# A change to a kernel

A Trainium2 kernel in Tile for eight cores. Each change is traced through the code before it is run; then its result is given, and at the end why.

## The inputs

From the reference program:

~~~python
D_MODEL = 1024
BATCH = 1
SEQ = 256
DEPTH = 2
POOL_WINDOWS = (2, 4, 8, 16)
N_POOL_GROUPS = 4
POOL_GROUP_DIM = 64
POOL_WIDTH = N_POOL_GROUPS * POOL_GROUP_DIM
DIFF_HEADS = 6
DIFF_HEAD_DIM = 64
DIFF_V_DIM = 2 * DIFF_HEAD_DIM
DIFF_QK = 2 * DIFF_HEADS * DIFF_HEAD_DIM
DIFF_WIDTH = DIFF_HEADS * DIFF_V_DIM
DIFF_QBLOCK = 128
CONV_CH = 256
CONV_WIDTH = 31
MOBA_HEADS = 6
MOBA_HEAD_DIM = 128
MOBA_WIDTH = MOBA_HEADS * MOBA_HEAD_DIM
MOBA_BLOCK = 256
MOBA_TOPK = 3
MOBA_QCHUNK = 16
MIX_WIDTH = POOL_WIDTH + DIFF_WIDTH
AB_IN = POOL_WIDTH + 2 * DIFF_QK + DIFF_WIDTH
CD_IN = 2 * CONV_CH + 3 * MOBA_WIDTH
D_FF = -(-8 * D_MODEL // (3 * 256)) * 256
N_AB = (DEPTH + 1) // 2
N_CD = DEPTH // 2
EPS = 1e-6
NEG = -1e30
kernel_name = "hybrid_pool_diffattn_conformer_moba_trunk"
_drawn_inputs = setup_float32
def setup_float32(seed: int = 0) -> dict:
    key = jax.random.key(0)
    ks = jax.random.split(key, 20)
    f32 = jnp.float32
    def nrm(k, shape, s):
        return jax.random.normal(k, shape, f32) * s
    return {
        "x": nrm(ks[0], (BATCH, SEQ, D_MODEL), 1.0),
        "norm_mix_g": 1.0 + nrm(ks[1], (DEPTH, D_MODEL), 0.02),
        "norm_ffn_g": 1.0 + nrm(ks[2], (DEPTH, D_MODEL), 0.02),
        "norm_final_g": 1.0 + nrm(ks[3], (D_MODEL,), 0.02),
        "ab_w_in": nrm(ks[4], (N_AB, D_MODEL, AB_IN), D_MODEL ** -0.5),
        "ab_w_out": nrm(ks[5], (N_AB, MIX_WIDTH, D_MODEL), MIX_WIDTH ** -0.5),
        "pool_w": nrm(ks[6], (N_AB, N_POOL_GROUPS, POOL_GROUP_DIM, POOL_GROUP_DIM), POOL_GROUP_DIM ** -0.5),
        "pool_scale": 1.0 + nrm(ks[7], (N_AB, POOL_WIDTH), 0.02),
        "diff_lambda": nrm(ks[8], (N_AB, 4, DIFF_HEAD_DIM), 0.1),
        "diff_subln_g": 1.0 + nrm(ks[9], (N_AB, DIFF_V_DIM), 0.02),
        "cd_w_in": nrm(ks[10], (N_CD, D_MODEL, CD_IN), D_MODEL ** -0.5),
        "cd_w_out": nrm(ks[11], (N_CD, MIX_WIDTH, D_MODEL), MIX_WIDTH ** -0.5),
        "conv_w": nrm(ks[12], (N_CD, CONV_WIDTH, CONV_CH), CONV_WIDTH ** -0.5),
        "conv_b": nrm(ks[13], (N_CD, CONV_CH), 0.02),
        "conv_ln_g": 1.0 + nrm(ks[14], (N_CD, CONV_CH), 0.02),
        "conv_ln_b": nrm(ks[15], (N_CD, CONV_CH), 0.02),
        "ffn_w_gate": nrm(ks[16], (DEPTH, D_MODEL, D_FF), D_MODEL ** -0.5),
        "ffn_w_up": nrm(ks[17], (DEPTH, D_MODEL, D_FF), D_MODEL ** -0.5),
        "ffn_w_down": nrm(ks[18], (DEPTH, D_FF, D_MODEL), D_FF ** -0.5),
    }
def setup_float32(seed=0):
    import zlib
    import numpy as np
    out = dict(_drawn_inputs(seed))
    spreads = {}
    factors = {'norm_ffn_g': 3.253,
     'norm_final_g': 3.013,
     'pool_scale': 7.182,
     'diff_subln_g': 3.933,
     'conv_b': 5.781,
     'conv_ln_g': 8.0,
     'conv_ln_b': 8.0}
    for name, (base, spread) in spreads.items():
        noise = np.random.default_rng([zlib.crc32(name.encode()), seed]).standard_normal(out[name].shape)
        drawn = base * np.exp(spread * noise) if base else spread * noise
        out[name] = __import__('jax').numpy.asarray(drawn.astype(out[name].dtype))
    for name, factor in factors.items():
        out[name] = (out[name] * factor).astype(out[name].dtype)
    return out
def setup_inputs():
    return {k: jnp.asarray(v).astype(jnp.bfloat16) for k, v in setup_float32(0).items()}
~~~

## The kernel

This version passes the check below.

~~~python
import numpy as np
import ml_dtypes
import concourse.bass as bass
from concourse import mybir
AF = mybir.ActivationFunctionType
ALU = mybir.AluOpType
AX = mybir.AxisListType
BF = mybir.dt.bfloat16
F32 = mybir.dt.float32
ALL = ("core_a", "core_b", "hbm")
EPS = 1e-6
WINDOWS = (2, 4, 8, 16)
def input_shard_spec():
    return {
        "ab_w_out": (None, None, ALL),
        "cd_w_out": (None, None, ALL),
        "ffn_w_gate": (None, None, ALL),
        "ffn_w_up": (None, None, ALL),
        "ffn_w_down": (None, ALL, None),
    }
def _bf(a):
    return np.ascontiguousarray(a.astype(ml_dtypes.bfloat16))
def _consts():
    i = np.arange(128)
    ident = np.eye(128, dtype=np.float32)
    mask = np.where(i[None, :] <= i[:, None], 0.0, -1e30).astype(np.float32)
    c1 = _bf(np.concatenate([ident, mask], axis=1))
    bands = []
    s, t = i[:, None], i[None, :]
    for w in WINDOWS:
        inside = ((t - s) >= 0) & ((t - s) < w)
        first = np.where(inside, 1.0 / np.minimum(t + 1, w), 0.0) - ident
        own = np.where(inside, 1.0 / w, 0.0) - ident
        prev = np.where((t + 128 - s) < w, 1.0 / w, 0.0)
        bands += [first, own, prev]
    cband = _bf(np.concatenate(bands, axis=1))
    wide = np.zeros((128, 15 * 128), np.float32)
    wide[:, 7 * 128:8 * 128] = ident
    sel = np.zeros((128, 8, 128), np.float32)
    for p in range(128):
        for c in range(8):
            sel[p, c, (p % 16) * 8 + c] = 1.0
    same = (i[:, None] // 8 == i[None, :] // 8).astype(np.float32)
    spread = (np.arange(8)[:, None] == (i[None, :] % 8)).astype(np.float32)
    return dict(c1=c1, cband=cband, wide=_bf(wide), sel=_bf(sel.reshape(128, 1024)),
                same=np.ascontiguousarray(same), spread=_bf(spread))
def kernel(tc, ins, outs):
    nc = tc.nc
    groups = [list(range(8))]
    pid = nc.partition_id()
    cst = {k: nc.inline_tensor(v, name="cst_" + k) for k, v in _consts().items()}
    x = ins["x"][0]
    out = outs[0][0]
    from contextlib import ExitStack
    with ExitStack() as es:
        pool = es.enter_context(tc.sbuf_pool(name="sbuf", bufs=1))
        wk = es.enter_context(tc.sbuf_pool(name="work", bufs=2))
        pa = es.enter_context(tc.psum_pool(name="pacc", bufs=4))
        pt = es.enter_context(tc.psum_pool(name="ptr", bufs=2))
        ps = es.enter_context(tc.psum_pool(name="pst", bufs=2))
        names = ["y0", "h0", "r0", "n0", "y1", "h1"]
        land = {(n, X): pool.tile([128, 8, 128], BF, name=f"l_{n}_{X}") for n in names for X in (0, 1)}
        for X in (0, 1):
            land["r1", X] = pool.tile([128, 1024], BF, name=f"l_r1_{X}")
            land["o", X] = pool.tile([128, 8, 128], BF, name=f"l_o_{X}")
        xt = [pool.tile([128, 1024], BF, name=f"x{X}") for X in (0, 1)]
        for X in (0, 1):
            nc.sync.dma_start(out=xt[X][:], in_=x[X * 128:(X + 1) * 128, :])
        for n in ("h0", "n0", "h1"):
            for X in (0, 1):
                land[n + "s", X] = pool.tile([128, 8, 1], F32, name=f"l_{n}s_{X}")
        keys = list(land)
        with tc.collective(replica_groups=groups, shared_outs=[land[k][:] for k in keys], sems=len(keys)) as cc:
            sem = dict(zip(keys, cc.sems))
            def prog(role):
                _role(nc, tc, cc, sem, land, pool, wk, pa, pt, ps, ins, cst, xt, x, out, pid, role)
            with tc.If(pid == 0) as c0:
                prog(0)
            with c0.Else():
                with tc.If(pid == 1) as c1:
                    prog(1)
                with c1.Else():
                    prog(2)
def _role(nc, tc, cc, sem, land, pool, wk, pa, pt, ps, ins, cst, xt, x, out, pid, role):
    attn = role == 2
    mm = nc.tensor.matmul
    act = nc.scalar.activation
    V = nc.vector
    nc.scalar.preload_act_table_set("exp_and_others")
    def sb(shape, dtype, name):
        return pool.tile(shape, dtype, name=f"{name}")
    def tmp(shape, dtype, tag):
        return wk.tile(shape, dtype, name=tag)
    def acc(n=512):
        return pa.tile([128, n], F32, name="acc")
    def tr(n=1024):
        return pt.tile([128, n], BF, name="tr")
    def small(n=512):
        return ps.tile([128, n], F32, name="st")
    c1 = sb([128, 256], BF, "c1")
    nc.scalar.dma_start(out=c1[:], in_=cst["c1"][:, :])
    ident, mask = c1[:, 0:128], c1[:, 128:256]
    nv = 12 if attn else 82
    vr = sb([128, 128], BF, "vr")
    def own(src):
        return src[:, bass.ds(pid * 128, 128)] if attn else src[:, role * 128:(role + 1) * 128]
    nc.scalar.dma_start(out=vr[0:8, :], in_=ins["norm_mix_g"][0].rearrange("(k p) -> k p", p=128))
    nc.scalar.dma_start(out=vr[8:9, :], in_=own(ins["norm_ffn_g"][0:1, :]))
    nc.scalar.dma_start(out=vr[9:10, :], in_=own(ins["norm_mix_g"][1:2, :]))
    nc.scalar.dma_start(out=vr[10:11, :], in_=own(ins["norm_ffn_g"][1:2, :]))
    nc.scalar.dma_start(out=vr[11:12, :], in_=ins["diff_subln_g"][:, :])
    if not attn:
        for r0, n in ((12, "pool_scale"), (14, "conv_b"), (16, "conv_ln_g"), (18, "conv_ln_b")):
            nc.scalar.dma_start(out=vr[r0:r0 + 2, :], in_=ins[n][:, :].rearrange("a (k p) -> (a k) p", p=128))
        nc.scalar.dma_start(out=vr[20:82, :], in_=ins["conv_w"][0].rearrange("a (k p) -> (a k) p", p=128))
    def wload(eng, name, src, k=8):
        f = src.shape[1]
        t = sb([128, k, f], BF, name)
        for k0 in range(0, k, 4):
            eng.dma_start(out=t[:, k0:k0 + 4, :], in_=src[k0 * 128:(k0 + 4) * 128, :].rearrange("(k p) f -> p k f", p=128))
        return t
    w0, w1 = ins["ab_w_in"][0], ins["cd_w_in"][0]
    def load_qkv(name, w, base):
        t = sb([128, 8, 384], BF, name)
        v = w[:, base:base + 2304].rearrange("(k p) (j c) -> p k j c", p=128, j=3)
        for k in range(0, 8, 2):
            for j in range(3):
                nc.sync.dma_start(out=t[:, k:k + 2, j * 128:(j + 1) * 128],
                                  in_=w[k * 128:(k + 2) * 128, bass.ds(pid * 128 + (base + j * 768 - 256), 128)].rearrange("(k p) f -> p k f", p=128))
        return t
    if attn:
        win0 = load_qkv("win0", w0, 256)
    else:
        win0 = wload(nc.sync, "win0", w0[:, role * 128:(role + 1) * 128])
    xc = sb([128, 2, 128], BF, "xc")
    xcol = x[:, bass.ds(pid * 128, 128)] if attn else x[:, role * 128:(role + 1) * 128]
    nc.sync.dma_start(out=xc[:], in_=xcol.rearrange("(k p) f -> p k f", p=128))
    if attn:
        lam_r = sb([128, 256], BF, "lam_r")
        nc.scalar.dma_start(out=lam_r[:], in_=ins["diff_lambda"][:, :, :].rearrange("a b c -> a (b c)").partition_broadcast(128)
                            if False else ins["diff_lambda"][0].flatten().partition_broadcast(128))
    else:
        bands = sb([128, 2, 3, 128], BF, "bands")
        nc.scalar.dma_start(out=bands[:], in_=cst["cband"][:, role * 768:(role + 1) * 768].rearrange("p (g k t) -> p g k t", g=2, k=3))
        pw = sb([128, 128], BF, "pw")
        nc.gpsimd.memset(pw[:], 0.0)
        for g in (0, 1):
            nc.scalar.dma_start(out=pw[g * 64:(g + 1) * 64, g * 64:(g + 1) * 64], in_=ins["pool_w"][0, 2 * role + g])
    wo0 = wload(nc.sync, "wo0", ins["ab_w_out"][0])
    wg, wu, wd = [None, None], [None, None], [None, None]
    def load_ffn(l):
        wg[l] = wload(nc.sync, f"wg{l}", ins["ffn_w_gate"][l])
        wu[l] = wload(nc.sync, f"wu{l}", ins["ffn_w_up"][l])
        d = ins["ffn_w_down"][l]
        t = sb([128, 3, 1024], BF, f"wd{l}")
        for k0 in (0, 1):
            nc.sync.dma_start(out=t[:, k0, :], in_=d[k0 * 128:(k0 + 1) * 128, :])
        nc.sync.dma_start(out=t[0:96, 2, :], in_=d[256:352, :])
        wd[l] = t
    load_ffn(0)
    if attn:
        win1 = load_qkv("win1", w1, 512)
    else:
        win1 = wload(nc.sync, "win1", w1[:, 0:512])
    wo1 = wload(nc.sync, "wo1", ins["cd_w_out"][0])
    load_ffn(1)
    er = sb([128, 1024], BF, "er")
    wide = cst["wide"]
    nc.sync.dma_start(out=er[:], in_=wide[:, bass.ds(896 - pid * 128, 1024)] if attn else wide[:, 896 - role * 128:1920 - role * 128])
    sel = sb([128, 8, 128], BF, "sel")
    nc.sync.dma_start(out=sel[:], in_=cst["sel"][:, :].rearrange("p (c m) -> p c m", c=8))
    same = sb([128, 128], F32, "same")
    nc.sync.dma_start(out=same[:], in_=cst["same"][:, :])
    spread = sb([8, 128], BF, "spread")
    nc.sync.dma_start(out=spread[:], in_=cst["spread"][:, :])
    g8 = sb([8, 128], BF, "g8")
    nc.sync.dma_start(out=g8[:], in_=ins["norm_final_g"][:].rearrange("(c f) -> c f", f=128))
    ones = sb([128, 128], BF, "ones")
    V.memset(ones[:], 1.0)
    vp = tr()
    nc.tensor.transpose(vp[:, 0:nv], vr[0:nv, :], ident[0:nv, 0:nv])
    vec = sb([128, 84], F32, "vec")
    V.tensor_copy(vec[:, 0:nv], vp[:, 0:nv])
    if attn:
        gsub = sb([128, 1], F32, "gsub")
        V.tensor_scalar(gsub[:], vec[:, 11:12], 0.8, None, op0=ALU.mult)
        lp = sb([128, 2, 64], F32, "lp")
        lr = lam_r[:].rearrange("p (a b c) -> p a b c", a=2, b=2)
        V.tensor_tensor(lp[:], lr[:, :, 0, :], lr[:, :, 1, :], op=ALU.mult)
        ls = sb([128, 2], F32, "ls")
        V.tensor_reduce(ls[:], lp[:], axis=AX.X, op=ALU.add)
        le = sb([128, 2], F32, "le")
        act(le[:], ls[:], AF.Exp)
        nlam = sb([128, 1], F32, "nlam")
        V.scalar_tensor_tensor(nlam[:], le[:, 1:2], -0.2, le[:, 0:1], op0=ALU.add, op1=ALU.subtract)
    h = [sb([128, 128], F32, f"h{X}") for X in (0, 1)]
    xcp = tr()
    for X in (0, 1):
        nc.tensor.transpose(xcp[:, X * 128:(X + 1) * 128], xc[:, X, :], ident)
    for X in (0, 1):
        V.tensor_copy(h[X][:], xcp[:, X * 128:(X + 1) * 128])
    def send(key, src, **pat):
        inc = cc.remote_dma_broadcast_einops(land[key][:], src, remote_sem=sem[key], **pat)
        cc.wait_inc(sem[key], inc, acquire=[land[key][:]])
    def gather(n, X, src):
        send((n, X), src, repeat="R p f -> S p R f")
    mhalf = sb([128, 1], F32, "mhalf")
    V.memset(mhalf[:], -0.5)
    def rsqrt(ss, scale, tag):
        m = tmp([128, 1], F32, tag + "m")
        V.tensor_scalar(m[:], ss, scale, EPS, op0=ALU.mult, op1=ALU.add)
        r = tmp([128, 1], F32, tag + "r")
        nc.gpsimd.tensor_tensor(r[:], m[:], mhalf[:], op=ALU.pow)
        return r
    hgp = {}
    def prescale(X, col):
        t = sb([128, 128], F32, f"hgp{col}{X}")
        V.tensor_scalar(t[:], h[X][:], vec[:, col:col + 1], None, op0=ALU.mult)
        hgp[X] = t
    def publish(n, X, p, col):
        hn = sb([128, 128], F32, f"h_{n}{X}")
        V.tensor_tensor(hn[:], p, h[X][:], op=ALU.add)
        hg = sb([128, 128], BF, f"hg_{n}{X}")
        V.scalar_tensor_tensor(hg[:], p, vec[:, col:col + 1], hgp[X][:], op0=ALU.mult, op1=ALU.add)
        gather(n, X, hg[:])
        sq = tmp([128, 128], BF, "sq")
        act(sq[:], hn[:], AF.Square)
        ss = small()
        mm(ss[:, 0:1], sq[:], ones[:, 0:1], start=True, stop=True)
        st = sb([128, 1], F32, f"st_{n}{X}")
        V.tensor_copy(st[:], ss[:, 0:1])
        gather(n + "s", X, st[:])
        h[X] = hn
    def token_rstd(n, X):
        ss = tmp([128, 1], F32, "tss")
        V.tensor_reduce(ss[:], land[n + "s", X][:].rearrange("p r b -> p (r b)"), axis=AX.X, op=ALU.add)
        return rsqrt(ss[:], 1.0 / 1024, "t")
    kT, vS = [None, None], [None, None]
    qz = [None, None]
    if attn:
        for X in (0, 1):
            qz[X] = sb([128, 2, 128], BF, f"qz{X}")
            V.memset(qz[X][:], 0.0)
    def qkv(X, src, win, rstd, qscale, l):
        p = acc()
        for k in range(8):
            mm(p[:, 0:384], src[:, k, :], win[:, k, :], start=(k == 0), stop=(k == 7))
        q = tmp([128, 256], BF, "qk")
        V.tensor_scalar(q[:], p[:, 0:256], rstd[:], None, op0=ALU.mult)
        v = sb([128, 128], BF, f"v{l}{X}")
        act(v[:], p[:, 256:384], AF.Copy, scale=rstd[:])
        t = tr()
        for j in (0, 1):
            nc.tensor.transpose(t[:, j * 128:(j + 1) * 128], q[:, j * 128:(j + 1) * 128], ident)
        qT = sb([128, 128], BF, f"qT{l}{X}")
        k_ = sb([128, 128], BF, f"kT{l}{X}")
        V.tensor_copy(k_[:], t[:, 128:256])
        kT[X], vS[X] = k_, v
        if l == 1:
            act(qT[:], t[:, 0:128], AF.Copy, scale=qscale)
            return [qT[:]]
        for u in (0, 1):
            rows = slice(u * 64, (u + 1) * 64)
            act(qz[X][rows, u, :], t[rows, 0:128], AF.Copy, scale=qscale)
        return [qz[X][:, u, :] for u in (0, 1)]
    def softmax(X, qT, subs):
        nk = 128 * (X + 1)
        s = acc()
        sv = s[:, 0:subs * nk].rearrange("p (s k) -> p s k", s=subs)
        for u in range(subs):
            for kt in range(X + 1):
                o = sv[:, u, kt * 128:(kt + 1) * 128]
                mm(o, qT[u], kT[kt][:], start=True, stop=(kt != X))
                if kt == X:
                    mm(o, ident, mask, start=False, stop=True)
        nm = tmp([128, subs], F32, f"nm{subs}")
        V.tensor_reduce(nm[:], sv, axis=AX.X, op=ALU.max, negate=True)
        P = tmp([128, subs, nk], BF, f"P{subs}{X}")
        sm = tmp([128, subs], F32, f"sm{subs}")
        for u in range(subs):
            act(P[:, u, :], sv[:, u, :], AF.Exp, bias=nm[:, u:u + 1], accum_out=sm[:, u:u + 1])
        ri = tmp([128, subs], F32, f"ri{subs}")
        V.reciprocal(ri[:], sm[:])
        return P, ri
    def transposed(a, n, tag):
        t = tr()
        for j in range(n):
            nc.tensor.transpose(t[:, j * 128:(j + 1) * 128], a[:, j * 128:(j + 1) * 128], ident)
        o = tmp([128, n, 128], BF, tag)
        V.tensor_copy(o[:].rearrange("p a b -> p (a b)"), t[:, 0:n * 128])
        return o
    xT = [None, None]
    def l0_pre(X):
        sq = tmp([128, 1024], BF, "xsq")
        ss = tmp([128, 1], F32, "xss")
        act(sq[:], xt[X][:], AF.Square, accum_out=ss[:])
        r = rsqrt(ss[:], 1.0 / 1024, "x")
        t = tr()
        for k in range(8):
            nc.tensor.transpose(t[:, k * 128:(k + 1) * 128], xt[X][:, k * 128:(k + 1) * 128], ident)
        xT[X] = sb([128, 8, 128], BF, f"xT{X}")
        V.tensor_tensor(xT[X][:], t[:].rearrange("p (k t) -> p k t", k=8),
                        vec[:, 0:8].unsqueeze(2).to_broadcast([128, 8, 128]), op=ALU.mult)
        return r
    def l0_attn(X):
        r = l0_pre(X)
        qT = qkv(X, xT[X], win0, r, 0.125, 0)
        P, ri = softmax(X, qT, 2)
        nk = 128 * (X + 1)
        r1 = tmp([128, 1], F32, "r1n")
        V.tensor_tensor(r1[:], ri[:, 1:2], nlam[:], op=ALU.mult)
        t1 = tmp([128, nk], BF, f"t1{X}")
        V.tensor_scalar(t1[:], P[:, 1, :], r1[:], None, op0=ALU.mult)
        a = tmp([128, nk], BF, f"a{X}")
        V.scalar_tensor_tensor(a[:], P[:, 0, :], ri[:, 0:1], t1[:], op0=ALU.mult, op1=ALU.add)
        aT = transposed(a, X + 1, f"aT{X}")
        o = small()
        for kt in range(X + 1):
            mm(o[:, 0:128], aT[:, kt, :], vS[kt][:], start=(kt == 0), stop=(kt == X))
        sq = tmp([128, 128], BF, "osq")
        ss = tmp([128, 1], F32, "oss")
        act(sq[:], o[:, 0:128], AF.Square, accum_out=ss[:])
        rr = rsqrt(ss[:], 1.0 / 128, "o")
        y = tmp([128, 128], BF, "y")
        V.tensor_scalar(y[:], o[:, 0:128], rr[:], None, op0=ALU.mult)
        t = tr()
        nc.tensor.transpose(t[:, 0:128], y[:], ident)
        yT = sb([128, 128], BF, f"yT0{X}")
        V.tensor_scalar(yT[:], t[:, 0:128], gsub[:], None, op0=ALU.mult)
        gather("y0", X, yT[:])
    uS = [None, None]
    def l0_pool(X):
        r = l0_pre(X)
        p = acc()
        for k in range(8):
            mm(p[:, 0:128], xT[X][:, k, :], win0[:, k, :], start=(k == 0), stop=(k == 7))
        u = sb([128, 128], BF, f"u{X}")
        V.tensor_scalar(u[:], p[:, 0:128], r[:], None, op0=ALU.mult)
        uS[X] = u
        dT = small()
        for g in (0, 1):
            cols = slice(g * 64, (g + 1) * 64)
            if X == 0:
                mm(dT[cols, 0:128], uS[0][:, cols], bands[:, g, 0, :], start=True, stop=True)
            else:
                mm(dT[cols, 0:128], uS[0][:, cols], bands[:, g, 2, :], start=True, stop=False)
                mm(dT[cols, 0:128], uS[1][:, cols], bands[:, g, 1, :], start=False, stop=True)
        d = tmp([128, 128], BF, "dT")
        V.tensor_copy(d[:], dT[:, 0:128])
        yp = small()
        mm(yp[:, 0:128], pw[:], d[:], start=True, stop=True)
        yT = sb([128, 128], BF, f"yT0{X}")
        sc = vec[:, 12 + role:13 + role]
        V.tensor_scalar(yT[:], yp[:, 0:128], sc, None, op0=ALU.mult)
        gather("y0", X, yT[:])
    hb = {}
    def out_proj(X, l):
        Y = land[f"y{l}", X]
        p = small()
        w = wo0 if l == 0 else wo1
        for k in range(8):
            if l == 1 and k < 2:
                rhs = Y[:, 0:2, k * 64:(k + 1) * 64]
                o = p[:, 0:128].rearrange("p (a b) -> p a b", a=2)
            else:
                rhs, o = Y[:, k, :], p[:, 0:128]
            mm(o, w[:, k, :], rhs, start=(k == 0), stop=(k == 7))
        publish(f"h{l}", X, p[:, 0:128], 8 if l == 0 else 10)
        if l == 0:
            prescale(X, 9)
        else:
            hb[X] = sb([128, 128], BF, f"hb{X}")
            act(hb[X][:], h[X][:], AF.Copy)
    def ffn(X, l):
        H = land[f"h{l}", X]
        r = token_rstd(f"h{l}", X)
        rh = tmp([128, 1], F32, "rh")
        V.tensor_scalar(rh[:], r[:], 0.5, None, op0=ALU.mult)
        r2 = tmp([128, 1], F32, "r2")
        V.tensor_tensor(r2[:], r[:], rh[:], op=ALU.mult)
        g, u = acc(), acc()
        for k in range(8):
            mm(g[:, 0:352], H[:, k, :], wg[l][:, k, :], start=(k == 0), stop=(k == 7))
        for k in range(8):
            mm(u[:, 0:352], H[:, k, :], wu[l][:, k, :], start=(k == 0), stop=(k == 7))
        a = tmp([128, 352], BF, "fa")
        th = tmp([128, 352], BF, "fth")
        act(th[:], g[:, 0:352], AF.Tanh, scale=rh[:])
        gs = tmp([128, 352], BF, "fgs")
        V.tensor_scalar(gs[:], g[:, 0:352], r2[:], None, op0=ALU.mult)
        w = tmp([128, 352], BF, "fw")
        V.scalar_tensor_tensor(w[:], th[:], 1.0, gs[:], op0=ALU.add, op1=ALU.mult)
        V.tensor_tensor(a[:], u[:, 0:352], w[:], op=ALU.mult)
        t = tr()
        for j in (0, 1):
            nc.tensor.transpose(t[:, j * 128:(j + 1) * 128], a[:, j * 128:(j + 1) * 128], ident)
        nc.tensor.transpose(t[0:96, 256:384], a[:, 256:352], ident)
        aT = tmp([128, 3, 128], BF, "faT")
        V.tensor_copy(aT[:, 0:2, :].rearrange("p a b -> p (a b)"), t[:, 0:256])
        V.tensor_copy(aT[0:96, 2, :], t[0:96, 256:384])
        kk = [128, 128, 96]
        part = sb([128, 8, 128], BF, f"part{l}{X}")
        if l == 0:
            for half in (0, 1):
                p = acc()
                for dt in range(4):
                    c = (half * 4 + dt) * 128
                    for j in range(3):
                        mm(p[:, dt * 128:(dt + 1) * 128], wd[l][0:kk[j], j, c:c + 128], aT[0:kk[j], j, :],
                           start=(j == 0), stop=(j == 2))
                dst = part[:, half * 4:half * 4 + 4, :].rearrange("p a b -> p (a b)")
                if half == 0:
                    act(dst, p[:], AF.Copy)
                else:
                    V.tensor_copy(dst, p[:])
            send(("r0", X), part[:], rearrange="R p S f -> S p R f")
        else:
            pf = part[:].rearrange("p a b -> p (a b)")
            for half in (0, 1):
                p = acc()
                c = slice(half * 512, half * 512 + 512)
                mm(p[:], hb[X][:], er[:, c], start=True, stop=False)
                for j in range(3):
                    mm(p[:], aT[0:kk[j], j, :], wd[l][0:kk[j], j, c], start=False, stop=(j == 2))
                if half == 0:
                    act(pf[:, c], p[:], AF.Copy)
                else:
                    V.tensor_copy(pf[:, c], p[:])
            send(("r1", X), pf, rearrange="R (S t) f -> S (R t) f")
    def reduce0(X):
        R = land["r0", X]
        p = small()
        for k in range(8):
            mm(p[:, 0:128], ident, R[:, k, :], start=(k == 0), stop=(k == 7))
        publish("n0", X, p[:, 0:128], 9)
        prescale(X, 10)
    def l1_attn(X):
        H = land["n0", X]
        r = token_rstd("n0", X)
        qT = qkv(X, H, win1, r, 128 ** -0.5, 1)
        P, ri = softmax(X, qT, 1)
        nk = 128 * (X + 1)
        a = tmp([128, nk], BF, f"a{X}")
        V.tensor_scalar(a[:], P[:, 0, :], ri[:], None, op0=ALU.mult)
        aT = transposed(a, X + 1, f"aT{X}")
        o = small()
        for kt in range(X + 1):
            mm(o[:, 0:128], vS[kt][:], aT[:, kt, :], start=(kt == 0), stop=(kt == X))
        yT = sb([128, 128], BF, f"yT1{X}")
        V.tensor_copy(yT[:], o[:, 0:128])
        gather("y1", X, yT[:])
    def l1_conv(X):
        t0 = X * 128 + role * 64
        lo = max(t0 - 30, 0)
        n, pad = t0 + 64 - lo, 30 - (t0 - lo)
        segs = []
        pos = lo
        while pos < t0 + 64:
            hx = pos // 128
            end = min((hx + 1) * 128, t0 + 64)
            segs.append((hx, pos - hx * 128, end - pos, pos - lo))
            pos = end
        pr = [acc(), acc()]
        for hx, s, m, o in segs:
            H = land["n0", hx]
            for c in (2, 3, 0, 1):
                for k in range(8):
                    mm(pr[c // 2][:, (c % 2) * 94 + o:(c % 2) * 94 + o + m], win1[:, k, c * 128:(c + 1) * 128],
                       H[:, k, s:s + m], start=(k == 0), stop=(k == 7))
        r = token_rstd("n0", X)
        dr = tmp([128, 128], F32, "cdr")
        V.tensor_scalar(dr[:], ident, r[:], None, op0=ALU.mult)
        rp = small()
        mm(rp[:, 0:128], onesf[:], dr[:], start=True, stop=True)
        act(Rall[:, X * 128:(X + 1) * 128], rp[:, 0:128], AF.Copy)
        Rb = Rall[:, lo:lo + n].unsqueeze(1).to_broadcast([128, 2, n])
        uv = pr[0][:, 0:188].rearrange("p (c t) -> p c t", c=2)[:, :, 0:n]
        bv = pr[1][:, 0:188].rearrange("p (c t) -> p c t", c=2)[:, :, 0:n]
        br = tmp([128, 2, 94], F32, "cbr")
        V.tensor_tensor(br[:, :, 0:n], bv, Rb, op=ALU.mult)
        e = tmp([128, 2, 94], F32, "ce")
        act(e[:, :, 0:n], br[:, :, 0:n], AF.Tanh, scale=0.5)
        ur = tmp([128, 2, 94], F32, "cur")
        V.tensor_tensor(ur[:, :, 0:n], uv, Rb, op=ALU.mult)
        hg = tmp([128, 2, 94], BF, "chg")
        if pad:
            V.memset(hg[:, :, 0:pad], 0.0)
        for c in (0, 1):
            V.scalar_tensor_tensor(hg[:, c, pad:94], e[:, c, 0:n], 1.0, ur[:, c, 0:n], op0=ALU.add, op1=ALU.mult)
        cp = acc()
        for c in (0, 1):
            for j in range(31):
                mm(cp[:, c * 64:(c + 1) * 64], diag[:, j, c, :], hg[:, c, j:j + 64], start=(j == 0), stop=(j == 30))
        cb = tmp([128, 2, 64], BF, "cb")
        act(cb[:, 0, :], cp[:, 0:64], AF.Identity, bias=vec[:, 14:15])
        V.tensor_scalar(cb[:, 1, :], cp[:, 64:128], vec[:, 15:16], None, op0=ALU.add)
        dp = acc()
        for c in (0, 1):
            for c2 in (c, 1 - c):
                mm(dp[:, c * 64:(c + 1) * 64], centre[:, 0 if c2 == c else 1, :], cb[:, c2, :], start=(c2 == c), stop=(c2 != c))
        dq = tmp([128, 2, 64], BF, "cdq")
        act(dq[:].rearrange("p a b -> p (a b)"), dp[:, 0:128], AF.Square)
        va = small()
        for c in (0, 1):
            mm(va[0:64, 0:1], dq[:, c, :], ones[:, 0:1], start=(c == 0), stop=(c == 1))
        vm = tmp([64, 1], F32, "cvm")
        V.tensor_scalar(vm[:], va[0:64, 0:1], 1.0 / 256, EPS, op0=ALU.mult, op1=ALU.add)
        rs = tmp([64, 1], F32, "crs")
        nc.gpsimd.tensor_tensor(rs[:], vm[:], mhalf[0:64, :], op=ALU.pow)
        ds = tmp([64, 64], F32, "cds")
        V.tensor_scalar(ds[:], ident[0:64, 0:64], rs[:], None, op0=ALU.mult)
        rb = small()
        mm(rb[:, 0:64], onesf[0:64, :], ds[:], start=True, stop=True)
        rbs = tmp([128, 64], F32, "crbs")
        act(rbs[:], rb[:, 0:64], AF.Copy)
        z = tmp([128, 2, 64], F32, "cz")
        V.tensor_tensor(z[:], dp[:, 0:128].rearrange("p (c t) -> p c t", c=2), rbs[:].unsqueeze(1).to_broadcast([128, 2, 64]), op=ALU.mult)
        zh = tmp([128, 2, 64], F32, "czh")
        for c in (0, 1):
            V.tensor_scalar(zh[:, c, :], z[:, c, :], lnh[:, c:c + 1], lnh[:, 2 + c:3 + c], op0=ALU.mult, op1=ALU.add)
        tz = tmp([128, 2, 64], F32, "ctz")
        act(tz[:], zh[:], AF.Tanh)
        yT = sb([128, 128], BF, f"yT1{X}")
        fl = lambda t: t[:].rearrange("p a b -> p (a b)")
        V.scalar_tensor_tensor(yT[:], fl(tz), 1.0, fl(zh), op0=ALU.add, op1=ALU.mult)
        gather("y1", X, yT[:])
    def final(X):
        R = land["r1", X]
        p = small()
        for c in range(8):
            mm(p[:, 0:128], sel[:, c, :], R[:, c * 128:(c + 1) * 128], start=(c == 0), stop=(c == 7))
        sq = tmp([128, 128], F32, "zsq")
        ss = tmp([128, 1], F32, "zss")
        act(sq[:], p[:, 0:128], AF.Square, accum_out=ss[:])
        tot = small()
        mm(tot[:, 0:1], same[:], ss[:], start=True, stop=True)
        r = rsqrt(tot[:, 0:1], 1.0 / 1024, "z")
        o = sb([128, 128], BF, f"o{X}")
        V.scalar_tensor_tensor(o[:], p[:, 0:128], r[:], gf[:], op0=ALU.mult, op1=ALU.mult)
        gather("o", X, o[:])
        if role == 0:
            dst = out[X * 128:(X + 1) * 128, :].rearrange("(R t) (c f) -> (t c) R f", R=8, f=128) if False else \
                out[X * 128:(X + 1) * 128, :].flatten().rearrange("(R p f) -> p R f", R=8, p=128)
            nc.sync.dma_start(out=dst, in_=land["o", X][:])
    mixer0 = l0_attn if attn else l0_pool
    mixer1 = l1_attn if attn else l1_conv
    mixer0(0)
    mixer0(1)
    prescale(0, 8)
    prescale(1, 8)
    out_proj(0, 0)
    out_proj(1, 0)
    if not attn:
        diag = sb([128, 31, 2, 128], BF, "diag")
        wh = sb([128, 62], F32, "wh")
        V.tensor_scalar(wh[:], vec[:, 20:82], 0.5, None, op0=ALU.mult)
        for j in range(31):
            for c in (0, 1):
                V.tensor_scalar(diag[:, j, c, :], ident, wh[:, 2 * j + c:2 * j + c + 1], None, op0=ALU.mult)
        centre = sb([128, 2, 128], BF, "centre")
        V.memset(centre[:, 1, :], -1.0 / 256)
        V.tensor_scalar(centre[:, 0, :], ident, -1.0 / 256, None, op0=ALU.add)
        onesf = sb([128, 128], F32, "onesf")
        V.memset(onesf[:], 1.0)
        Rall = sb([128, 256], F32, "Rall")
        lnh = sb([128, 4], F32, "lnh")
        V.tensor_scalar(lnh[:], vec[:, 16:20], 0.5, None, op0=ALU.mult)
    ffn(0, 0)
    ffn(1, 0)
    gp = small()
    mm(gp[:, 0:128], spread[:], g8[:], start=True, stop=True)
    gf = sb([128, 128], F32, "gf")
    V.tensor_copy(gf[:], gp[:, 0:128])
    reduce0(0)
    reduce0(1)
    mixer1(0)
    mixer1(1)
    out_proj(0, 1)
    out_proj(1, 1)
    ffn(0, 1)
    ffn(1, 1)
    final(0)
    final(1)
~~~

## The check

Each version is built for the chip and then run in the instruction-level simulator with its race detector on. The run must end, and the outputs must be finite and agree with the reference within bounds. A version can fail by a data race, a semaphore race, a deadlock, NaN or inf, wrong values, a read of memory that it has not written, or a refusal by the build. The simulator fills memory that was never written with NaN and refuses most reads of bytes that still belong to an earlier tile. Tile gives a tile its slot at its first write; tiles of one tag take their slots in the order in which the code first writes them, while other ready work may be reordered; a deadlock over slots is found when the kernel is built. The race detector takes semaphore waits and drains, with what follows from them, as order. Queue order serves between TensorE's matmuls and transposes, except in the row-tile case below; on another engine it does not order a compute instruction's write after an earlier compute instruction's read, whatever the distance. It also counts as data races, when nothing orders them, two engines on one PSUM bank and 32-partition quadrant, reads included; two matmuls from different row tiles of one tiling mode into one bank and quadrant; and two Pool instructions in which different Q7 cores both read or both write the same 16 partitions, the cores being counted from each operand's start partition. A wait on an engine's compute instruction covers its earlier compute instructions. Most reads of SBUF or PSUM bytes last written under another tensor's name are refused, padding included.

## Change 1, to the kernel above

~~~diff
--- before.py
+++ after.py
@@ -72,8 +72,10 @@
         keys = list(land)
         with tc.collective(replica_groups=groups, shared_outs=[land[k][:] for k in keys], sems=len(keys)) as cc:
             sem = dict(zip(keys, cc.sems))
+            order = {mybir.EngineType.PE, mybir.EngineType.Activation, mybir.EngineType.DVE, mybir.EngineType.Pool}
             def prog(role):
-                _role(nc, tc, cc, sem, land, pool, wk, pa, pt, ps, ins, cst, xt, x, out, pid, role)
+                with tc.manual_schedule(engines=order):
+                    _role(nc, tc, cc, sem, land, pool, wk, pa, pt, ps, ins, cst, xt, x, out, pid, role)
             with tc.If(pid == 0) as c0:
                 prog(0)
             with c0.Else():
@@ -225,6 +227,7 @@
         gather(n, X, hg[:])
         sq = tmp([128, 128], BF, "sq")
         act(sq[:], hn[:], AF.Square)
+        yield
         ss = small()
         mm(ss[:, 0:1], sq[:], ones[:, 0:1], start=True, stop=True)
         st = sb([128, 1], F32, f"st_{n}{X}")
@@ -245,43 +248,53 @@
         p = acc()
         for k in range(8):
             mm(p[:, 0:384], src[:, k, :], win[:, k, :], start=(k == 0), stop=(k == 7))
+        yield
+        r = rstd() if callable(rstd) else rstd
         q = tmp([128, 256], BF, "qk")
-        V.tensor_scalar(q[:], p[:, 0:256], rstd[:], None, op0=ALU.mult)
+        V.tensor_scalar(q[:], p[:, 0:256], r[:], None, op0=ALU.mult)
         v = sb([128, 128], BF, f"v{l}{X}")
-        act(v[:], p[:, 256:384], AF.Copy, scale=rstd[:])
+        act(v[:], p[:, 256:384], AF.Copy, scale=r[:])
+        yield
         t = tr()
         for j in (0, 1):
             nc.tensor.transpose(t[:, j * 128:(j + 1) * 128], q[:, j * 128:(j + 1) * 128], ident)
-        qT = sb([128, 128], BF, f"qT{l}{X}")
         k_ = sb([128, 128], BF, f"kT{l}{X}")
         V.tensor_copy(k_[:], t[:, 128:256])
         kT[X], vS[X] = k_, v
         if l == 1:
+            qT = sb([128, 128], BF, f"qT{l}{X}")
             act(qT[:], t[:, 0:128], AF.Copy, scale=qscale)
-            return [qT[:]]
-        for u in (0, 1):
-            rows = slice(u * 64, (u + 1) * 64)
-            act(qz[X][rows, u, :], t[rows, 0:128], AF.Copy, scale=qscale)
-        return [qz[X][:, u, :] for u in (0, 1)]
-    def softmax(X, qT, subs):
+            qTs[X] = [qT[:]]
+        else:
+            for u in (0, 1):
+                rows = slice(u * 64, (u + 1) * 64)
+                act(qz[X][rows, u, :], t[rows, 0:128], AF.Copy, scale=qscale)
+            qTs[X] = [qz[X][:, u, :] for u in (0, 1)]
+        yield
+    qTs = [None, None]
+    def softmax(X, subs, res):
+        qT = qTs[X]
         nk = 128 * (X + 1)
         s = acc()
         sv = s[:, 0:subs * nk].rearrange("p (s k) -> p s k", s=subs)
         for u in range(subs):
             for kt in range(X + 1):
                 o = sv[:, u, kt * 128:(kt + 1) * 128]
-                mm(o, qT[u], kT[kt][:], start=True, stop=(kt != X))
                 if kt == X:
-                    mm(o, ident, mask, start=False, stop=True)
+                    mm(o, ident, mask, start=True, stop=False)
+                mm(o, qT[u], kT[kt][:], start=(kt != X), stop=True)
+        yield
         nm = tmp([128, subs], F32, f"nm{subs}")
         V.tensor_reduce(nm[:], sv, axis=AX.X, op=ALU.max, negate=True)
+        yield
         P = tmp([128, subs, nk], BF, f"P{subs}{X}")
         sm = tmp([128, subs], F32, f"sm{subs}")
         for u in range(subs):
             act(P[:, u, :], sv[:, u, :], AF.Exp, bias=nm[:, u:u + 1], accum_out=sm[:, u:u + 1])
+        yield
         ri = tmp([128, subs], F32, f"ri{subs}")
         V.reciprocal(ri[:], sm[:])
-        return P, ri
+        res += [P, ri]
     def transposed(a, n, tag):
         t = tr()
         for j in range(n):
@@ -290,22 +303,26 @@
         V.tensor_copy(o[:].rearrange("p a b -> p (a b)"), t[:, 0:n * 128])
         return o
     xT = [None, None]
+    xr = [None, None]
     def l0_pre(X):
         sq = tmp([128, 1024], BF, "xsq")
         ss = tmp([128, 1], F32, "xss")
         act(sq[:], xt[X][:], AF.Square, accum_out=ss[:])
-        r = rsqrt(ss[:], 1.0 / 1024, "x")
+        xr[X] = rsqrt(ss[:], 1.0 / 1024, "x")
         t = tr()
         for k in range(8):
             nc.tensor.transpose(t[:, k * 128:(k + 1) * 128], xt[X][:, k * 128:(k + 1) * 128], ident)
         xT[X] = sb([128, 8, 128], BF, f"xT{X}")
         V.tensor_tensor(xT[X][:], t[:].rearrange("p (k t) -> p k t", k=8),
                         vec[:, 0:8].unsqueeze(2).to_broadcast([128, 8, 128]), op=ALU.mult)
-        return r
+        yield
+    def l0_attn_in(X):
+        yield from l0_pre(X)
+        yield from qkv(X, xT[X], win0, xr[X], 0.125, 0)
     def l0_attn(X):
-        r = l0_pre(X)
-        qT = qkv(X, xT[X], win0, r, 0.125, 0)
-        P, ri = softmax(X, qT, 2)
+        res = []
+        yield from softmax(X, 2, res)
+        P, ri = res
         nk = 128 * (X + 1)
         r1 = tmp([128, 1], F32, "r1n")
         V.tensor_tensor(r1[:], ri[:, 1:2], nlam[:], op=ALU.mult)
@@ -313,14 +330,18 @@
         V.tensor_scalar(t1[:], P[:, 1, :], r1[:], None, op0=ALU.mult)
         a = tmp([128, nk], BF, f"a{X}")
         V.scalar_tensor_tensor(a[:], P[:, 0, :], ri[:, 0:1], t1[:], op0=ALU.mult, op1=ALU.add)
+        yield
         aT = transposed(a, X + 1, f"aT{X}")
+        yield
         o = small()
         for kt in range(X + 1):
             mm(o[:, 0:128], aT[:, kt, :], vS[kt][:], start=(kt == 0), stop=(kt == X))
+        yield
         sq = tmp([128, 128], BF, "osq")
         ss = tmp([128, 1], F32, "oss")
         act(sq[:], o[:, 0:128], AF.Square, accum_out=ss[:])
         rr = rsqrt(ss[:], 1.0 / 128, "o")
+        yield
         y = tmp([128, 128], BF, "y")
         V.tensor_scalar(y[:], o[:, 0:128], rr[:], None, op0=ALU.mult)
         t = tr()
@@ -328,15 +349,18 @@
         yT = sb([128, 128], BF, f"yT0{X}")
         V.tensor_scalar(yT[:], t[:, 0:128], gsub[:], None, op0=ALU.mult)
         gather("y0", X, yT[:])
+        yield
     uS = [None, None]
+    def l0_pool_in(X):
+        yield from l0_pre(X)
     def l0_pool(X):
-        r = l0_pre(X)
         p = acc()
         for k in range(8):
             mm(p[:, 0:128], xT[X][:, k, :], win0[:, k, :], start=(k == 0), stop=(k == 7))
         u = sb([128, 128], BF, f"u{X}")
-        V.tensor_scalar(u[:], p[:, 0:128], r[:], None, op0=ALU.mult)
+        V.tensor_scalar(u[:], p[:, 0:128], xr[X][:], None, op0=ALU.mult)
         uS[X] = u
+        yield
         dT = small()
         for g in (0, 1):
             cols = slice(g * 64, (g + 1) * 64)
@@ -347,12 +371,13 @@
                 mm(dT[cols, 0:128], uS[1][:, cols], bands[:, g, 1, :], start=False, stop=True)
         d = tmp([128, 128], BF, "dT")
         V.tensor_copy(d[:], dT[:, 0:128])
+        yield
         yp = small()
         mm(yp[:, 0:128], pw[:], d[:], start=True, stop=True)
         yT = sb([128, 128], BF, f"yT0{X}")
-        sc = vec[:, 12 + role:13 + role]
-        V.tensor_scalar(yT[:], yp[:, 0:128], sc, None, op0=ALU.mult)
+        V.tensor_scalar(yT[:], yp[:, 0:128], vec[:, 12 + role:13 + role], None, op0=ALU.mult)
         gather("y0", X, yT[:])
+        yield
     hb = {}
     def out_proj(X, l):
         Y = land[f"y{l}", X]
@@ -365,39 +390,48 @@
             else:
                 rhs, o = Y[:, k, :], p[:, 0:128]
             mm(o, w[:, k, :], rhs, start=(k == 0), stop=(k == 7))
-        publish(f"h{l}", X, p[:, 0:128], 8 if l == 0 else 10)
+        yield from publish(f"h{l}", X, p[:, 0:128], 8 if l == 0 else 10)
         if l == 0:
             prescale(X, 9)
         else:
             hb[X] = sb([128, 128], BF, f"hb{X}")
             act(hb[X][:], h[X][:], AF.Copy)
-    def ffn(X, l):
+        yield
+    gu = [None, None]
+    def ffn_in(X, l):
         H = land[f"h{l}", X]
+        g, u = acc(), acc()
+        for k in range(8):
+            mm(g[:, 0:352], H[:, k, :], wg[l][:, k, :], start=(k == 0), stop=(k == 7))
         r = token_rstd(f"h{l}", X)
         rh = tmp([128, 1], F32, "rh")
         V.tensor_scalar(rh[:], r[:], 0.5, None, op0=ALU.mult)
         r2 = tmp([128, 1], F32, "r2")
         V.tensor_tensor(r2[:], r[:], rh[:], op=ALU.mult)
-        g, u = acc(), acc()
-        for k in range(8):
-            mm(g[:, 0:352], H[:, k, :], wg[l][:, k, :], start=(k == 0), stop=(k == 7))
+        yield
         for k in range(8):
             mm(u[:, 0:352], H[:, k, :], wu[l][:, k, :], start=(k == 0), stop=(k == 7))
-        a = tmp([128, 352], BF, "fa")
         th = tmp([128, 352], BF, "fth")
         act(th[:], g[:, 0:352], AF.Tanh, scale=rh[:])
         gs = tmp([128, 352], BF, "fgs")
         V.tensor_scalar(gs[:], g[:, 0:352], r2[:], None, op0=ALU.mult)
         w = tmp([128, 352], BF, "fw")
         V.scalar_tensor_tensor(w[:], th[:], 1.0, gs[:], op0=ALU.add, op1=ALU.mult)
+        yield
+        a = tmp([128, 352], BF, "fa")
         V.tensor_tensor(a[:], u[:, 0:352], w[:], op=ALU.mult)
+        gu[X] = a
+        yield
+    def ffn_out(X, l):
+        a = gu[X]
         t = tr()
         for j in (0, 1):
             nc.tensor.transpose(t[:, j * 128:(j + 1) * 128], a[:, j * 128:(j + 1) * 128], ident)
         nc.tensor.transpose(t[0:96, 256:384], a[:, 256:352], ident)
         aT = tmp([128, 3, 128], BF, "faT")
         V.tensor_copy(aT[:, 0:2, :].rearrange("p a b -> p (a b)"), t[:, 0:256])
-        V.tensor_copy(aT[0:96, 2, :], t[0:96, 256:384])
+        act(aT[0:96, 2, :], t[0:96, 256:384], AF.Copy)
+        yield
         kk = [128, 128, 96]
         part = sb([128, 8, 128], BF, f"part{l}{X}")
         if l == 0:
@@ -413,6 +447,7 @@
                     act(dst, p[:], AF.Copy)
                 else:
                     V.tensor_copy(dst, p[:])
+                yield
             send(("r0", X), part[:], rearrange="R p S f -> S p R f")
         else:
             pf = part[:].rearrange("p a b -> p (a b)")
@@ -426,30 +461,38 @@
                     act(pf[:, c], p[:], AF.Copy)
                 else:
                     V.tensor_copy(pf[:, c], p[:])
+                yield
             send(("r1", X), pf, rearrange="R (S t) f -> S (R t) f")
+        yield
     def reduce0(X):
         R = land["r0", X]
         p = small()
         for k in range(8):
             mm(p[:, 0:128], ident, R[:, k, :], start=(k == 0), stop=(k == 7))
-        publish("n0", X, p[:, 0:128], 9)
+        yield from publish("n0", X, p[:, 0:128], 9)
         prescale(X, 10)
+        yield
+    def l1_attn_in(X):
+        yield from qkv(X, land["n0", X], win1, lambda: token_rstd("n0", X), 128 ** -0.5, 1)
     def l1_attn(X):
-        H = land["n0", X]
-        r = token_rstd("n0", X)
-        qT = qkv(X, H, win1, r, 128 ** -0.5, 1)
-        P, ri = softmax(X, qT, 1)
+        res = []
+        yield from softmax(X, 1, res)
+        P, ri = res
         nk = 128 * (X + 1)
         a = tmp([128, nk], BF, f"a{X}")
         V.tensor_scalar(a[:], P[:, 0, :], ri[:], None, op0=ALU.mult)
+        yield
         aT = transposed(a, X + 1, f"aT{X}")
+        yield
         o = small()
         for kt in range(X + 1):
             mm(o[:, 0:128], vS[kt][:], aT[:, kt, :], start=(kt == 0), stop=(kt == X))
         yT = sb([128, 128], BF, f"yT1{X}")
         V.tensor_copy(yT[:], o[:, 0:128])
         gather("y1", X, yT[:])
-    def l1_conv(X):
+        yield
+    cv = [None, None]
+    def l1_conv_in(X):
         t0 = X * 128 + role * 64
         lo = max(t0 - 30, 0)
         n, pad = t0 + 64 - lo, 30 - (t0 - lo)
@@ -467,6 +510,7 @@
                 for k in range(8):
                     mm(pr[c // 2][:, (c % 2) * 94 + o:(c % 2) * 94 + o + m], win1[:, k, c * 128:(c + 1) * 128],
                        H[:, k, s:s + m], start=(k == 0), stop=(k == 7))
+        yield
         r = token_rstd("n0", X)
         dr = tmp([128, 128], F32, "cdr")
         V.tensor_scalar(dr[:], ident, r[:], None, op0=ALU.mult)
@@ -487,6 +531,10 @@
             V.memset(hg[:, :, 0:pad], 0.0)
         for c in (0, 1):
             V.scalar_tensor_tensor(hg[:, c, pad:94], e[:, c, 0:n], 1.0, ur[:, c, 0:n], op0=ALU.add, op1=ALU.mult)
+        cv[X] = hg
+        yield
+    def l1_conv(X):
+        hg = cv[X]
         cp = acc()
         for c in (0, 1):
             for j in range(31):
@@ -494,6 +542,7 @@
         cb = tmp([128, 2, 64], BF, "cb")
         act(cb[:, 0, :], cp[:, 0:64], AF.Identity, bias=vec[:, 14:15])
         V.tensor_scalar(cb[:, 1, :], cp[:, 64:128], vec[:, 15:16], None, op0=ALU.add)
+        yield
         dp = acc()
         for c in (0, 1):
             for c2 in (c, 1 - c):
@@ -503,6 +552,7 @@
         va = small()
         for c in (0, 1):
             mm(va[0:64, 0:1], dq[:, c, :], ones[:, 0:1], start=(c == 0), stop=(c == 1))
+        yield
         vm = tmp([64, 1], F32, "cvm")
         V.tensor_scalar(vm[:], va[0:64, 0:1], 1.0 / 256, EPS, op0=ALU.mult, op1=ALU.add)
         rs = tmp([64, 1], F32, "crs")
@@ -513,6 +563,7 @@
         mm(rb[:, 0:64], onesf[0:64, :], ds[:], start=True, stop=True)
         rbs = tmp([128, 64], F32, "crbs")
         act(rbs[:], rb[:, 0:64], AF.Copy)
+        yield
         z = tmp([128, 2, 64], F32, "cz")
         V.tensor_tensor(z[:], dp[:, 0:128].rearrange("p (c t) -> p c t", c=2), rbs[:].unsqueeze(1).to_broadcast([128, 2, 64]), op=ALU.mult)
         zh = tmp([128, 2, 64], F32, "czh")
@@ -524,17 +575,21 @@
         fl = lambda t: t[:].rearrange("p a b -> p (a b)")
         V.scalar_tensor_tensor(yT[:], fl(tz), 1.0, fl(zh), op0=ALU.add, op1=ALU.mult)
         gather("y1", X, yT[:])
+        yield
     def final(X):
         R = land["r1", X]
         p = small()
         for c in range(8):
             mm(p[:, 0:128], sel[:, c, :], R[:, c * 128:(c + 1) * 128], start=(c == 0), stop=(c == 7))
+        yield
         sq = tmp([128, 128], F32, "zsq")
         ss = tmp([128, 1], F32, "zss")
         act(sq[:], p[:, 0:128], AF.Square, accum_out=ss[:])
+        yield
         tot = small()
         mm(tot[:, 0:1], same[:], ss[:], start=True, stop=True)
         r = rsqrt(tot[:, 0:1], 1.0 / 1024, "z")
+        yield
         o = sb([128, 128], BF, f"o{X}")
         V.scalar_tensor_tensor(o[:], p[:, 0:128], r[:], gf[:], op0=ALU.mult, op1=ALU.mult)
         gather("o", X, o[:])
@@ -542,42 +597,52 @@
             dst = out[X * 128:(X + 1) * 128, :].rearrange("(R t) (c f) -> (t c) R f", R=8, f=128) if False else \
                 out[X * 128:(X + 1) * 128, :].flatten().rearrange("(R p f) -> p R f", R=8, p=128)
             nc.sync.dma_start(out=dst, in_=land["o", X][:])
-    mixer0 = l0_attn if attn else l0_pool
-    mixer1 = l1_attn if attn else l1_conv
-    mixer0(0)
-    mixer0(1)
-    prescale(0, 8)
-    prescale(1, 8)
-    out_proj(0, 0)
-    out_proj(1, 0)
-    if not attn:
-        diag = sb([128, 31, 2, 128], BF, "diag")
-        wh = sb([128, 62], F32, "wh")
+    def run(*steps):
+        live = [[d, g] for d, g in steps]
+        while live:
+            for one in list(live):
+                if one[0] > 0:
+                    one[0] -= 1
+                elif next(one[1], StopIteration) is StopIteration:
+                    live.remove(one)
+    def setup1():
+        prescale(0, 8)
+        prescale(1, 8)
+        gp = small()
+        mm(gp[:, 0:128], spread[:], g8[:], start=True, stop=True)
+        V.tensor_copy(gf[:], gp[:, 0:128])
+        if attn:
+            return
         V.tensor_scalar(wh[:], vec[:, 20:82], 0.5, None, op0=ALU.mult)
         for j in range(31):
             for c in (0, 1):
                 V.tensor_scalar(diag[:, j, c, :], ident, wh[:, 2 * j + c:2 * j + c + 1], None, op0=ALU.mult)
-        centre = sb([128, 2, 128], BF, "centre")
         V.memset(centre[:, 1, :], -1.0 / 256)
         V.tensor_scalar(centre[:, 0, :], ident, -1.0 / 256, None, op0=ALU.add)
+        V.memset(onesf[:], 1.0)
+        V.tensor_scalar(lnh[:], vec[:, 16:20], 0.5, None, op0=ALU.mult)
+    gf = sb([128, 128], F32, "gf")
+    if not attn:
+        diag = sb([128, 31, 2, 128], BF, "diag")
+        wh = sb([128, 62], F32, "wh")
+        centre = sb([128, 2, 128], BF, "centre")
         onesf = sb([128, 128], F32, "onesf")
-        V.memset(onesf[:], 1.0)
         Rall = sb([128, 256], F32, "Rall")
         lnh = sb([128, 4], F32, "lnh")
-        V.tensor_scalar(lnh[:], vec[:, 16:20], 0.5, None, op0=ALU.mult)
-    ffn(0, 0)
-    ffn(1, 0)
-    gp = small()
-    mm(gp[:, 0:128], spread[:], g8[:], start=True, stop=True)
-    gf = sb([128, 128], F32, "gf")
-    V.tensor_copy(gf[:], gp[:, 0:128])
-    reduce0(0)
-    reduce0(1)
-    mixer1(0)
-    mixer1(1)
-    out_proj(0, 1)
-    out_proj(1, 1)
-    ffn(0, 1)
-    ffn(1, 1)
-    final(0)
-    final(1)
+    in0, mix0 = (l0_attn_in, l0_attn) if attn else (l0_pool_in, l0_pool)
+    in1, mix1 = (l1_attn_in, l1_attn) if attn else (l1_conv_in, l1_conv)
+    run((0, in0(0)), (0, in0(1)))
+    run((0, mix0(0)), (0, mix0(1)))
+    setup1()
+    run((0, out_proj(0, 0)), (1, out_proj(1, 0)))
+    run((0, ffn_in(0, 0)))
+    run((0, ffn_in(1, 0)), (2, ffn_out(0, 0)))
+    run((0, ffn_out(1, 0)))
+    run((0, reduce0(0)), (1, reduce0(1)))
+    run((0, in1(0)), (0, in1(1)))
+    run((0, mix1(0)), (0, mix1(1)))
+    run((0, out_proj(0, 1)), (1, out_proj(1, 1)))
+    run((0, ffn_in(0, 1)))
+    run((0, ffn_in(1, 1)), (2, ffn_out(0, 1)))
+    run((0, ffn_out(1, 1)))
+    run((0, final(0)), (1, final(1)))
~~~

### Trace

Step 1. Hunks in the diff's order.
- `prog` wraps `_role` in `tc.manual_schedule(engines=order)` for PE, Activation, DVE and Pool.
- `publish` becomes a generator with one `yield` before `ss = small()` (tag "st", pool `ps`).
- `qkv` takes a callable or a tile as `rstd`, yields twice and once at its end, and leaves its result in `qTs[X]`.
- `softmax` writes the mask matmul first, yields, and returns through `res`.
- `l0_pre` leaves its rstd in `xr[X]`; `l0_attn`/`l0_pool` are split into `_in` and mix parts.
- `out_proj` uses `yield from publish`.
- `ffn` is split into `ffn_in` and `ffn_out` (tags "acc", "tr"; `gu`); one copy moves to ScalarE.
- `reduce0`, `l1_attn`, `l1_conv` and `final` gain yields; `cv` carries `hg`.
- `run` interleaves generators; `setup1` gathers constants, with the tiles named beforehand.

Step 2. `run`. Each pass visits the live generators; a positive delay is counted down, else `next` runs to the next `yield`. With `(0, a), (1, b)`, pass 1 emits a's section 1, pass 2 emits a's section 2 and then b's section 1, pass 3 emits a's section 3 and then b's section 2. Slots available: `pacc` 4, `ptr` 2, `pst` 2, each tile one bank: 8 banks, all of PSUM.

Step 3. Does the new mask order spoil the accumulation? For X=1: kt=0 gives `start=True, stop=True`; kt=1 gives `mm(o, ident, mask, start=True, stop=False)` and then q·k with `start=False, stop=True`. The Trainium skill's PSUM page says that `first_mm` clears bits over the bank, not data, so the finished kt=0 columns survive, and the q·k product adds onto the mask columns just written. For u=1 the groups are again opened and closed in turn. The values are those of before.

Step 4. Layer 0 input. Both `l0_pre` run in pass 1: t(0), t(1) take the two "tr" slots, each read by its own `V.tensor_tensor` in that section. `vp` and `xcp` were consumed before them. `qkv` writes p(0), p(1) in "acc", read in the following section; its "tr" tiles come after those reads. `qz` halves outside `rows` are zero from the memset, and `qTs` is bound before any generator body runs. No slot is awaited from a later section.

Step 5. Layer 0 mixing, small tiles. Attention: o(0), o(1) are two "st" tiles, with their reads in the next two sections and no third "st" tile between. Pool: dT(0) is read by `V.tensor_copy(d[:], ...)` in its own section, then dT(1), then yp(0), yp(1). At most two are live. `uS[0]` is set in pass 1, before dT(1) reads it in pass 2.

Step 6. `setup1`: `gp` is read at once into `gf`. `diag`, `centre`, `onesf` and `lnh` are written here, before `l1_conv_in` and `l1_conv` read them. `Rall` is written in `l1_conv_in` for X=0 and then X=1; X=1 with role 0 reads `lo = 98`, n=94, thus columns 98..191, and both halves have been written.

Step 7. `out_proj` with delay 1. Pass 1: p(0), read by `hn` and by `hg`, then yield. Pass 2: ss(0) and its copy, then p(1). Pass 3: the end of a, then ss(1). Every p has all its readers emitted before the next small tile needs its slot: `publish` reads `p` only before its `yield`. `reduce0` has the same form. `hgp[X]` holds column 8, then 9, then 10 at the right times.

Step 8. FFN overlap. `ffn_in(1, 0)` writes g in pass 1, u in pass 2, and reads u in pass 3 for `a`; in pass 3 `ffn_out(0, 0)` does its transposes, and in pass 4 it writes its first `acc()`. g(1) is finished in pass 2 and u(1) in pass 3, and four "acc" slots serve. `gu[0]` and `gu[1]` are two "fa" tiles under `bufs=2`. ScalarE writes `aT[0:96, 2, :]` from PSUM to SBUF, a legal operand pair, and matmuls read only `0:kk[j]`.

Step 9. Convolution. `pr` takes two "acc" tiles per X, four in pass 1; all are consumed in pass 2. Then cp(0), cp(1), dp(0), dp(1): cp is read in its section, so four slots hold. "st": va(0), va(1) in pass 2; in pass 3 `vm` reads va(0) before rb(0) is written, and likewise for X=1. No cycle appears there. `hg` lives in "chg" with two slots, one per X.

Step 10. `final` with `run((0, final(0)), (1, final(1)))`. The sections are: (i) `p = small()` with eight matmuls; (ii) `act(sq[:], p[:, 0:128], AF.Square, accum_out=ss[:])`; (iii) `tot = small()`, matmul, `rsqrt`; (iv) `V.scalar_tensor_tensor(o[:], p[:, 0:128], r[:], gf[:], ...)`. Here p is read again in (iv), after tot has been written. Emission:
- pass 1: p(0) → "st", slot A.
- pass 2: `act` on p(0); p(1) → "st", slot B.
- pass 3: tot(0) → "st", a third tile; then `act` on p(1).
- pass 4: `o` of X=0 reads p(0); tot(1).
- pass 5: `o` of X=1 reads p(1).

Does any slot come free for tot(0)? Slot A is freed after `o` of X=0, which needs `r`, which `rsqrt` takes from tot(0). Slot B is freed after `o` of X=1, which needs tot(1), a tile of the same tag first written after tot(0). Both releases depend on tot(0) being written.

Step 11. Could reordering dissolve this? Tiles of one tag get their slots in the order of first writes in the code: p(0), p(1), tot(0), tot(1). PE is also in `order`, so the p(1) matmuls precede the tot(0) matmul. Earlier `st` tiles all have their readers before `final`, so they only leave two slots to share. Before the change the order was p(0), tot(0), p(1), tot(1), which fits into two slots. The cycle is independent of role: all three branches call the same `final`.

Step 12. Remaining: where `cc.wait_inc` puts its wait is not shown by the printed lines; nothing in the cycle of Step 10 rests on it. New operands in `l1_attn_in` (the lambda's `token_rstd`) read `land["n0s", X]`, which is gathered in `publish` before.

Step 13. Weighing. The only fault found is the slot cycle over "st" in the interleaved `final`: three live tiles for `bufs=2`, the third needed to release either of the first two. It holds on every schedule and is met when the kernel is built, before any race or value can be observed. The forecast is a deadlock.

Verdict before the run: it deadlocks (chance of passing: 3 in 100).

### Result

The version deadlocked.

~~~text
concourse.bass_interp.DeadlockException: Deadlock detected!
Tile st_1160 (needed by I-1161, InstMatmult from kernel.py::590) is waiting for a slot of tag 'st' (without tag= or offset=, a tile's tag is its name) of pool 'pst' (bufs=2); all of that tag's slots are held by st_1139, st_1151.
If the tiles on a line above must be live at the same time, raise bufs= for their tag or give some of them another tag.
Core 0, ins I-1163, InstTensorScalarPtr from kernel.py::213 deadlocked waiting for instruction I-1161, InstMatmult from kernel.py::590 to complete in instruction I-1163
Core 0, ins I-1165, InstTensorTensor from kernel.py::215 deadlocked waiting for instruction I-1163, InstTensorScalarPtr from kernel.py::213 to complete in instruction I-1165
Core 0, ins I-1170, InstTensorScalarPtr from kernel.py::594 deadlocked waiting for instruction I-1165, InstTensorTensor from kernel.py::215 to complete in instruction I-1170
Core 0, ins I-1170, InstTensorScalarPtr from kernel.py::594 deadlocked waiting for instruction I-1163, InstTensorScalarPtr from kernel.py::213 to start in instruction I-1170
Core 0, ins I-1171, InstRemoteDMABroadcastHostgenTriggerAnt from kernel.py::205 deadlocked waiting for instruction I-1170, InstTensorScalarPtr from kernel.py::594 to complete in instruction I-1171
Core 0, ins I-1171, InstRemoteDMABroadcastHostgenTriggerAnt from kernel.py::205 deadlocked waiting for instruction I-1165, InstTensorTensor from kernel.py::215 to start in instruction I-1171
Core 0, ins I-1172, InstRemoteWaitInc from kernel.py::206 deadlocked waiting for instruction I-1171, InstRemoteDMABroadcastHostgenTriggerAnt from kernel.py::205 to complete in instruction I-1172
Core 0, ins I-1173, InstDMACopy from kernel.py::599 deadlocked waiting for instruction I-1172, InstRemoteWaitInc from kernel.py::206 to complete in instruction I-1173
[cut]
~~~

## Trying a fix

Step 10 found it: `st_1160` is its tot(0), needed by matmul I-1161 at line 590; `st_1139` and `st_1151` are p(0) and p(1). The repair can remove the long-lived tile from "st". Moving `p` to "acc", four slots and idle by then, keeps the interleaving.

~~~diff
--- before.py
+++ after.py
@@ -579,5 +579,5 @@
     def final(X):
         R = land["r1", X]
-        p = small()
+        p = acc()
         for c in range(8):
             mm(p[:, 0:128], sel[:, c, :], R[:, c * 128:(c + 1) * 128], start=(c == 0), stop=(c == 7))
~~~

Both `p` tiles take "acc" slots whose earlier tiles were evacuated in `ffn_out`, so tot(0) and tot(1) have the two "st" slots to themselves. The PSUM total stays at eight banks, and the shape is the same. The remaining risk is a fault that the deadlock hid, in the attention arm or between cores; the other sections show at most two live "st" or "tr" tiles and four "acc" tiles, so a pass is likely. Chance of passing: 88 in 100.

The patched version passed the check.

The run confirms that moving `p` to "acc" removes the deadlock and that no second fault was hidden; the patched version was not run on a chip. The patch cures the fault and gives up no part of the change: `final` keeps its delay and its yields. Putting `tot` into "acc" instead would also leave only two tiles in "st" there, but no run tested that.

## Why change 1 failed

The deciding rule is stated with the check: a tile gets its slot at its first write, and tiles of one tag are first written in code order. A third live tile of a tag with `bufs=2` therefore waits for good when both earlier releases depend on it. Before the change `final(0)` was written out whole before `final(1)`, so at most two "st" tiles were live at a time.

On a chip. The build stops while the instructions are being ordered, so no program exists and nothing reaches a chip.

The trace in hindsight. Steps 10 and 11 decided it, from the printed code alone, and both hold.

Step 12's doubt about `cc.wait_inc` does not touch the cause: by default the call only declares a coming count and holds no engine, and in the message its I-1172 stands behind I-1171, downstream of the cycle.

To carry over. When two calls of a routine are interleaved by sections, list the first writes of each pool tag in the new order and check that every tile's last reader can run before a later tile of the tag needs its slot, above all a tile read again after a later tile of the same tag.
